# A change to a kernel

A Trainium2 kernel in raw Bass. Each change is traced through the code before it is run; then its result is given, and at the end why.

## The inputs

From the reference program:

~~~python
D_MODEL = 1024
BATCH = 1
SEQ = 512
DEPTH = 1
DEC_BATCH = 1
DEC_SEQ = 32
PAST_LEN = 256
CHUNK = 64
EPS = 1e-6
MLA_HEADS = 8
Q_LORA = 256
KV_LORA = 128
NOPE_DIM = 64
ROPE_DIM = 32
V_DIM = 64
ROPE_THETA = 10000.0
QBLK = 128
GLA_HEADS = 4
GLA_DK = 128
GLA_DV = 256
GATE_RANK = 16
GATE_TEMP = 16.0
GLA_BLOCK = 16
N_GROUPS = 4
EXPERTS_PER_GROUP = 8
N_EXPERTS = 32
TOP_K = 2
EXPERT_FF = 512
ROUTE_BLOCK = 128
IN_SPLITS = (Q_LORA, KV_LORA, ROPE_DIM, GLA_HEADS * GLA_DK, GLA_HEADS * GLA_DK, GLA_HEADS * GLA_DV, GATE_RANK, GLA_HEADS * GLA_DV, D_MODEL, D_MODEL)
IN_COLS = Q_LORA + KV_LORA + ROPE_DIM + 2 * GLA_HEADS * GLA_DK + 2 * GLA_HEADS * GLA_DV + GATE_RANK + 2 * D_MODEL
kernel_name = "streaming_mla_gla_hier_moe"
~~~

The reference program's inputs, by name, type and shape:

~~~text
x_prompt: float32 [1, 512, 1024]
x_sample: float32 [1, 32, 1024]
cache_ckv: float32 [1, 1, 256, 128]
cache_krope: float32 [1, 1, 256, 32]
state_gla: float32 [1, 1, 4, 128, 256]
w_in: float32 [1, 1024, 5552]
g_norm_mix: float32 [1, 1024]
g_qnorm: float32 [1, 256]
w_uq: float32 [1, 256, 768]
g_kvnorm: float32 [1, 128]
w_ukv: float32 [1, 128, 1024]
w_gate2: float32 [1, 16, 512]
b_gate2: float32 [1, 512]
g_gla_norm: float32 [1, 256]
w_branch_a: float32 [1, 512, 1024]
w_branch_b: float32 [1, 1024, 1024]
w_out: float32 [1, 1024, 1024]
g_norm_ffn: float32 [1, 1024]
w_router_group: float32 [1, 1024, 4]
b_router_group: float32 [1, 4]
w_router_expert: float32 [1, 1024, 32]
b_router_expert: float32 [1, 32]
w_exp_gate: float32 [1, 32, 1024, 512]
w_exp_up: float32 [1, 32, 1024, 512]
w_exp_down: float32 [1, 32, 512, 1024]
g_norm_final: float32 [1024]
~~~

## The kernel

This version passes the check below. Parts that the changes do not touch are left out, as marked.

~~~python
from contextlib import ExitStack
import numpy as np
import concourse.bass as bass
from concourse import mybir
ALU = mybir.AluOpType
ACT = mybir.ActivationFunctionType
AX = mybir.AxisListType
F32 = mybir.dt.float32
F32R = mybir.dt.float32r
BF16 = mybir.dt.bfloat16
U32 = mybir.dt.uint32
I32 = mybir.dt.int32
P = 128
D = 1024
SEQ, DEC, PAST = 512, 32, 256
TOK = SEQ + DEC
HALF = TOK // 2
NT = 5
ROWS = [P, P, P, P, DEC]
KD = D // P
EPS = 1e-6
HEADS, Q_LORA, KV_LORA, NOPE, ROPE, VD = 8, 256, 128, 64, 32, 64
QK = NOPE + ROPE
ATT_SCALE = float(1.0 / np.sqrt(QK))
GH, DK, DV, RANK = 4, 128, 256, 16
SUB = 32
GROUPS, PER_GROUP, NE, FF = 4, 8, 32, 512
SLOTS = 64
NMAIN = NE * SLOTS
NOVER = (2 * TOK) // (SLOTS + 1)
# ... lines 31 to 40 left out
CONST_AT = {}
# ... lines 42 to 47 left out
def shape_constants():
    c = np.zeros((P, NCONST), np.float32)
    def put(name, a):
        at, n = CONST_AT[name]
# ... lines 52 to 57 left out
    half = ROPE // 2
# ... lines 59 to 83 left out
WT = weight_tiles()
# ... lines 85 to 87 left out
def outputs():
    o = []
    for n, (k, j) in enumerate(WT):
# ... lines 91 to 95 left out
        if (k, j) == ("gv", 7):
            for c in range(NT):
                if c < 4:
                    o.append(("gr", EARLY_GR + c, WT_INDEX["gr", EARLY_GR + c]))
# ... lines 100 to 106 stand in the diff
for _o, (_k, _j, _w) in enumerate(OUT):
    if _w is not None:
# ... lines 109 to 111 left out
UNITS = [(hp, i, a) for hp in range(HEADS // 2) for i in range(NT) for a in range(2)]
# ... lines 113 to 118 left out
class Steps:
    def __init__(self, eng, sem):
        self.eng, self.sem, self.n = eng, sem, 0
# ... lines 122 to 124 left out
    def settle(self):
        self.eng.wait_ge(self.sem, self.n)
def hT_high(nc, act, i, hTf_ready, hT_hi, hT_f, hT_hi_ready):
    act.wait_ge(hTf_ready, i + 1)
    nc.scalar.copy(hT_hi[:, :, i * P:i * P + ROWS[i]], hT_f[i % 2][:, :, 0:ROWS[i]]).then_inc(hT_hi_ready, 1)
# ... lines 130 to 133 left out
def _build(nc, t, ctx):
    def sem(name):
        return ctx.enter_context(nc.semaphore(name))
    def flat(name):
        return t[name].rearrange("a b c -> (a b) c")
    BASE = 16512
# ... lines 140 to 150 left out
    R = Region(BASE)
    X = R("x_rows", [P, NT, D])
# ... lines 153 to 155 left out
    ones = R("ones", [P, P])
    eps_col = R("eps_col", [P, 1])
    qlow = R("qlow", [1, P], BF16)
    khigh = R("khigh", [1, P], BF16)
    g_mix = R("g_mix", [P, KD])
# ... lines 161 to 169 stand in the diff
    meta = R("meta", [1, NOVER + 1], I32)
    slotU = R("slotU", [P, 2 * NT], U32)
    gate = R("gate", [P, 2, NT])
    RING = R.at
    raw = [R(f"raw{n}", [P, D]) for n in range(NRAW)]
# ... lines 175 to 192 left out
    V = A("V", [P, 7, HEADS * VD])
# ... lines 194 to 248 left out
    YT = MG - 8 * TOK * 4
    assert MG >= MG0
    E_ = Region(YT)
    yT = E_("yT", [P, 8, TOK])
    mg_hi = E_("mg_hi", [P, 8, TOK], F32R)
# ... lines 254 to 260 stand in the diff
    assert W_.at - 16384 <= YT and W_.at <= MG
    K_ = Region(RING)
    xsb = K_("xsb", [P, D])
    xsT = K_("xsT", [P, KD, P])
# ... lines 265 to 272 left out
    def con(name, rows=P):
        at, n = CONST_AT[name]
        return cst[0:rows, at:at + n]
    proj = ctx.enter_context(nc.psum_tensor("proj", [P, 2, 2, 512], F32))
    bank = ctx.enter_context(nc.psum_tensor("bank", [P, 4, 512], F32))
# ... lines 278 to 286 left out
    x_loaded = [sem(f"x_loaded{i}") for i in range(NT)]
    w_loaded = [sem(f"w_loaded{n}") for n in range(NRAW)]
    proj_read = [sem(f"proj_read{n}") for n in range(2)]
# ... lines 290 to 307 left out
    w_split = sem("w_split")
    proj_done = sem("proj_done")
# ... lines 310 to 348 left out
    osq_ready = sem("osq_ready")
    og_ready = sem("og_ready")
# ... lines 351 to 367 stand in the diff
    xs_loaded = sem("xs_loaded")
    xsT_done = sem("xsT_done")
    xsT_copied = sem("xsT_copied")
    more_x = sem("more_x")
    more_w = sem("more_w")
    more_xT = sem("more_xT")
    more_xT_copied = sem("more_xT_copied")
# ... lines 375 to 388 left out
    const_loaded = sem("const_loaded")
    sides_loaded = sem("sides_loaded")
# ... lines 391 to 407 left out
    T_ = Region(RT)
    LG = T_("LG", [P, NT, GROUPS + NE])
    r5 = [T_(f"r5_{n}", [P, NT])[:, :] for n in range(4)]
    rG = T_("rG", [P, NT, GROUPS])[:, :, :]
    rOG = T_("rOG", [P, NT, GROUPS])[:, :, :]
    rPen = T_("rPen", [P, NT, GROUPS])[:, :, :]
    rE = T_("rE", [P, NT, NE])[:, :, :]
# ... lines 415 to 422 left out
    nb = T_("nb", [P, NE])[:, :]
    nb8 = T_("nb8", [P, NE, 8])[:, :, :]
# ... lines 425 to 430 stand in the diff
        def weight_source(n):
            kind, j = WT[n]
            dst = raw[n % NRAW]
            if kind == "kr":
                d3 = dst[:, :].rearrange("p (k c) -> p k c", k=KD)
                src = w_in.rearrange("(k p) c -> p k c", p=P)
# ... lines 437 to 439 left out
            if kind == "uq":
                d4 = dst[:, :].rearrange("p (k h c) -> p k h c", k=2, h=4)
                src = w_uq.rearrange("(k p) (h c) -> p k h c", p=P, c=QK)
# ... lines 443 to 451 left out
        def load_weights(n):
            if n >= NRAW:
                sp.wait_ge(w_split, n - NRAW + 1)
            for dst, src in weight_source(n):
                sp.dma_start(dst, src).then_inc(w_loaded[n % NRAW], 16)
        for i in range(NT):
            sp.dma_start(X[0:ROWS[i], i, :], x_src(i)).then_inc(x_loaded[i], 16)
            if i == 0:
                sp.dma_start(cst[:, :], t["shape_constants"]).then_inc(const_loaded, 16)
                sp.dma_start(g_mix[:, :], t["g_mix_cols"]).then_inc(const_loaded, 16)
# ... lines 462 to 467 stand in the diff
            sp.dma_start(w_kv[:, part * FF:(part + 1) * FF].rearrange("p (h c) -> p h c", c=NOPE),
                         w_ukv.rearrange("p (h t c) -> p t h c", t=2, c=NOPE)[:, part]).then_inc(kv_loaded, 16)
        sp.dma_start(caches[:, 0, :, :], t["cache_ckv"].rearrange("a b (c p) d -> p (a b c) d", p=P)).then_inc(caches_loaded, 16)
# ... lines 471 to 477 stand in the diff
        sp.dma_start(w_rt[:, :, 0:GROUPS], flat("w_router_group").rearrange("(k p) c -> p k c", p=P)).then_inc(sides_loaded, 16)
        sp.dma_start(w_rt[:, :, GROUPS:GROUPS + NE], flat("w_router_expert").rearrange("(k p) c -> p k c", p=P)).then_inc(sides_loaded, 16)
        for n in range(NRAW, len(WT)):
            load_weights(n)
            if n == WT_INDEX["gq", 2]:
                sp.wait_ge(out_copied, 1)
                sp.dma_start(t["ckv_prompt"].rearrange("a b (c p) d -> p (a b c) d", p=P), obuf[:, 0:4, :]).then_inc(lat_stored, 16)
                sp.dma_start(t["ckv_sample"].rearrange("a b p d -> (a b p) d"), obuf[0:DEC, 4, :]).then_inc(lat_stored, 16)
                sp.dma_start(t["krope_prompt"].rearrange("a b (c p) d -> p (a b c) d", p=P), kbuf[:, 0:4, :]).then_inc(lat_stored, 16)
                sp.dma_start(t["krope_sample"].rearrange("a b p d -> (a b p) d"), kbuf[0:DEC, 4, :]).then_inc(lat_stored, 16)
# ... lines 488 to 495 left out
            if n == WT_INDEX["gb", 1]:
                sp.wait_ge(ob_ready, GH)
                for i in range(NT):
                    sp.dma_start(X[0:ROWS[i], i, :], x_src(i)).then_inc(x_loaded[i], 16)
# ... lines 500 to 504 left out
        sp.wait_ge(proj_done, OUT_INDEX["wb", 7] + 1)
        sp.wait_ge(mg_ready, 8)
        for s in range(2):
            for part in range(3):
                if (s, part) == (1, 2):
                    sp.wait_ge(x2_ready, NT)
                load_expert(s, part, s)
        sp.wait_ge(xs_written, 16 * 2 * NT)
        sp.wait_ge(proj_done, len(OUT))
        sp.dma_start(xsb[:, :], xs[0:P, :]).then_inc(xs_loaded, 16)
        with sp.Fori(0, NE // 2 - 1) as q:
            sp.wait_ge(xsT_done, q + 1)
            sp.dma_start(xsb[:, :], xs[bass.ds(q * P + P, P), :]).then_inc(xs_loaded, 16)
            for s in range(2):
                sp.wait_ge(up_done[s], q + 1)
                load_expert(s, 0, q * 2 + 2 + s)
                load_expert(s, 1, q * 2 + 2 + s)
# ... lines 522 to 527 stand in the diff
                e = sp.value_load(meta[0:1, bass.ds(b, 1)], min_val=0, max_val=NE - 1)
# ... lines 529 to 534 left out
        for i in range(NT):
            sp.wait_ge(y_ready, i + 1)
            dst = flat("y_prompt")[i * P:(i + 1) * P, :] if i < 4 else flat("y_sample")
            sp.dma_start(dst, zo[i % 2][0:ROWS[i], :]).then_inc(y_stored[i % 2], 16)
# ... lines 539 to 543 left out
    def _(pool):
        def split(n):
# ... lines 546 to 548 left out
            nc.gpsimd.tensor_tensor(lo[:, 0:c], raw[n % NRAW][:, 0:c], hi[:, 0:c].bitcast(F32),
                                    ALU.subtract).then_inc(w_split, 1)
# ... lines 551 to 556 left out
        for n in range(len(WT)):
# ... lines 558 to 564 left out
            if n == WT_INDEX["uq", 1]:
                pool.wait_ge(zero_set, 1)
                pool.dma_start(xs.rearrange("(p r) d -> p r d", p=P), zero[:, :].unsqueeze(1).to_broadcast([P, NSLOT // P, D]))\
                    .then_inc(xs_zeroed, 16)
                more = ys[NMAIN:NSLOT, :].rearrange("(p r) d -> p r d", p=P)
# ... lines 570 to 576 stand in the diff
                    out=xs[:, :], out_offset=bass.IndirectOffsetOnAxis(ap=slotU[0:ROWS[i], c * NT + i:c * NT + i + 1], axis=0),
                    in_=h2[0:ROWS[i], i, :], in_offset=None).then_inc(xs_written, 16)
        def store(s, row, ready, n, done):
            pool.wait_ge(ready, n)
            for half in range(2):
                pool.dma_start(ys[bass.ds(row, SLOTS), half * FF:(half + 1) * FF],
                               yo[64 * half:64 * half + 64, s, :]).then_inc(done, 16)
        for s in range(2):
            pool.sem_inc(yo_free[s], 1)
        pool.sem_inc(more_free, 1)
        with pool.Fori(0, NE // 2) as q:
            for s in range(2):
                store(s, q * P + s * SLOTS, yo_ready[s], q + 1, ys_stored[s])
# ... lines 590 to 595 stand in the diff
                store(0, b * SLOTS + NMAIN, more_yo, b + 1, more_stored)
                pool.wait_ge(more_stored, b * 32 + 32)
                pool.sem_inc(more_free, 1)
# ... lines 599 to 610 left out
    def _(pe):
        ident = con("ident")
        emitted = [0]
        def take(kind, j):
            o = emitted[0]
            assert OUT[o][:2] == (kind, j), (OUT[o], kind, j)
            emitted[0] += 1
# ... lines 618 to 638 stand in the diff
            if i >= 2:
                pe.wait_ge(hTf_ready, i - 1)
            for k in range(KD):
                at = (k % 4) * P
                mm = pe.transpose(bank[:, 2 * (i % 2) + k // 4, at:at + r], xn[i % 2][0:r, k * P:(k + 1) * P], ident[0:r, 0:r])
# ... lines 644 to 652 left out
        pe.wait_ge(proj_read[1], OUT_INDEX["cq", 1] // 2 + 1)
        pe.wait_ge(proj_read[0], OUT_INDEX["cq", 0] // 2 + 1)
        for half in range(2):
# ... lines 656 to 659 left out
        pe.wait_ge(proj_read[0], OUT_INDEX["kv", 0] // 2 + 1)
        for half in range(2):
# ... lines 662 to 685 left out
        for b in range(7):
            o, slot = take("V", b)
# ... lines 688 to 690 left out
        def keys(hp):
            o, slot = take("K", hp)
# ... lines 693 to 751 left out
        for j in range(4):
# ... lines 753 to 759 stand in the diff
            if c == 4:
# ... lines 761 to 766 left out
        def turn_values(j):
            o = OUT_INDEX["gv", j]
            pe.wait_ge(proj_read[o % 2], o // 2 + 1)
# ... lines 770 to 773 left out
            pe.transpose(bank[0:DEC, 2 + j % 2, 0:P], gvT[j % 2][:, SEQ:TOK], ident).then_inc(gvT_done, 1)
# ... lines 775 to 780 left out
        def decays(c):
            L = ROWS[c]
# ... lines 783 to 791 left out
        for c in range(NT):
            L = ROWS[c]
            exK, exQ2, exKd, exQ1, _ = chunk_views(L, c)
# ... lines 795 to 816 left out
            o, slot = take("og", c)
# ... lines 818 to 832 left out
            o, slot = take("st", c)
# ... lines 834 to 837 left out
            mm.then_inc(proj_done, 1)
        def o_mean(h):
            o, slot = take("om", h)
# ... lines 841 to 845 left out
            mm.then_inc(proj_done, 1)
        for j in range(8):
# ... lines 848 to 856 left out
            if j == 0:
# ... lines 858 to 892 stand in the diff
        pe.matmul(bank[:, 0, 0:NT * NE], con("before"), Mf, start=True, stop=True)
# ... lines 894 to 901 stand in the diff
                          start=(k == 0), stop=(k == KD - 1))
                mm = pe.matmul(proj[64:64 + SLOTS, s, 0, :], xsT[:, k, cols], wu[:, k * FF:(k + 1) * FF],
                               start=(k == 0), stop=(k == KD - 1))
            mm.then_inc(done, 1)
        def turn_hidden(s, done):
# ... lines 907 to 909 left out
            mm.then_inc(done, 1)
        def down(s, wd, done):
# ... lines 912 to 915 left out
            mm.then_inc(done, 1)
        with pe.Fori(0, NE // 2) as q:
# ... lines 918 to 920 left out
            mm.then_inc(xsT_done, 1)
            pe.wait_ge(xsT_copied, q + 1)
# ... lines 923 to 926 left out
            for s in range(2):
# ... lines 928 to 930 left out
                pe.wait_ge(hT2_copied[s], q + 1)
# ... lines 932 to 937 stand in the diff
                pe.wait_ge(more_x, b * 16 + 16)
                for k in range(KD):
                    mm = pe.transpose(bank[:, k // 4, (k % 4) * P:(k % 4 + 1) * P], xsb[:, k * P:(k + 1) * P], ident)
                mm.then_inc(more_xT, 1)
                pe.wait_ge(more_xT_copied, b + 1)
# ... lines 943 to 950 left out
    def _(act):
        step = Steps(act, act_seq)
        need = [0] * NRAW
        def high(n):
# ... lines 955 to 957 left out
            nc.scalar.copy(whi[n % NSPLIT][:, 0:c], raw[n % NRAW][:, 0:c]).then_inc(w_high, 1)
        def out_of(kind, j):
            o = OUT_INDEX[kind, j]
            act.wait_ge(proj_done, o + 1)
            w = OUT[o][2]
            if w is not None and LAST_OUT[w] == o and w + NSPLIT < len(WT):
                high(w + NSPLIT)
            return o, proj[:, o % 2, :, 0:HALF]
        def halves(ap):
            return ap.rearrange("p (a b) -> p a b", a=2)
        def root_mean_square(junk, src, out, done):
            step(nc.scalar.activation(junk, src, ACT.Square, accum_out=out))
            step.settle()
            nc.scalar.activation(out, out, ACT.Sqrt, scale=1.0 / D, bias=eps_col[0:out.shape[0], :]).then_inc(done, 1)
# ... lines 972 to 983 left out
        def output_gate(j):
            o, ps = out_of("gr", j)
            nc.scalar.activation(halves(grs[:, j, :]), ps, ACT.Silu).then_inc(proj_read[o % 2], 1)
        for j in range(2):
            o, ps = out_of("cq", j)
            nc.scalar.copy(halves(cq[:, j, :]), ps)
            nc.scalar.activation(halves(cqs[:, j, :]), ps, ACT.Square).then_inc(proj_read[o % 2], 1)
        o, ps = out_of("kv", 0)
        nc.scalar.copy(halves(kvr[:, :]), ps)
        nc.scalar.activation(halves(kvs[:, :]), ps, ACT.Square).then_inc(proj_read[o % 2], 1)
        o, ps = out_of("kr", 0)
# ... lines 995 to 1004 left out
        for h in range(HEADS):
            o, ps = out_of("uq", h)
            nc.scalar.copy(halves(qT[:, h, :]), ps).then_inc(proj_read[o % 2], 1)
        for b in range(7):
            o, _ = out_of("V", b)
            r = P if b < 6 else DEC
            nc.scalar.copy(V[0:r, b, :], proj[0:r, o % 2, 0, :]).then_inc(proj_read[o % 2], 1)
        def keys(hp):
            o, _ = out_of("K", hp)
# ... lines 1014 to 1017 left out
            for a in range(2):
                last = nc.scalar.copy(kcat[hp % 2][0:NOPE, a, :].rearrange("p (c k) -> p c k", c=2),
# ... lines 1020 to 1023 left out
        def exps(u):
            hp, i, a = UNITS[u]
            r, _, _, n = unit_shape(i)
# ... lines 1027 to 1029 left out
            nc.scalar.activation(prob[u % 3][0:r, 0:n], bank[0:r, u % 2, 0:n], ACT.Exp, bias=stat[0:r, 1, u:u + 1],
                                 scale=ATT_SCALE, accum_out=stat[0:r, 2, u:u + 1]).then_inc(exp_done, 1)
# ... lines 1032 to 1059 left out
        for c in range(NT):
            L = ROWS[c]
# ... lines 1062 to 1064 left out
        for func, scale, bias in ((ACT.Exp, -1.0, 0.0), (ACT.Ln, 1.0, 1.0)):
# ... lines 1066 to 1069 left out
        for j in range(8):
            o, ps = out_of("gv", j)
# ... lines 1072 to 1074 left out
        def copy_decays(c):
            L = ROWS[c]
# ... lines 1077 to 1082 left out
        def exponentials(c):
            L = ROWS[c]
            _, _, _, exQ1, exD = chunk_views(L, c)
# ... lines 1086 to 1095 left out
        for c in range(NT):
            L = ROWS[c]
# ... lines 1098 to 1110 left out
            o, _ = out_of("og", c)
            src = proj[:, o % 2, :, :].rearrange("p a (n l) -> p (a n) l", n=4)[:, :, 0:L]
# ... lines 1113 to 1117 left out
        def o_root(h):
            o, ps = out_of("om", h)
# ... lines 1120 to 1125 left out
        def gate_value(n, kind, j):
            o, ps = out_of(kind, j)
            if j >= 1:
                u = OUT_INDEX[("wa", "wb")[n], j - 1]
                act.wait_ge(proj_read[u % 2], u // 2 + 1)
            nc.scalar.activation(halves(sg[n][:, :]), ps, ACT.Sigmoid).then_inc(proj_read[o % 2], 1)
        ogo = OUT_INDEX["og", 4]
        act.wait_ge(proj_read[ogo % 2], ogo // 2 + 1)
# ... lines 1134 to 1147 left out
        for j in range(8):
            if j:
                gate_value(0, "ga", j)
                out_of("wa", j)
            gate_value(1, "gb", j)
# ... lines 1153 to 1190 stand in the diff
            r = ROWS[i]
            act.wait_ge(comb_done, i + 1)
# ... lines 1193 to 1196 left out
    def _(dve):
        step = Steps(dve, dve_seq)
        v = nc.vector
        def out_of(kind, j):
            o = OUT_INDEX[kind, j]
            dve.wait_ge(proj_done, o + 1)
            return o, proj[:, o % 2, :, 0:HALF]
        def halves(ap):
            return ap.rearrange("p (a b) -> p a b", a=2)
        def inverse(out, root):
            step(v.reciprocal(out, root))
            step.settle()
# ... lines 1209 to 1212 left out
        v.memset(qlow[0:1, 0:64], 1.0)
        v.memset(qlow[0:1, 64:P], 0.0)
# ... lines 1215 to 1220 stand in the diff
        for i in range(NT):
            r = ROWS[i]
            dve.wait_ge(x_rms, i + 1)
# ... lines 1224 to 1230 stand in the diff
                src = bank[:, 2 * (i % 2) + b, :].rearrange("p (k c) -> p k c", k=4)[:, :, 0:r]
                last = v.tensor_tensor(hT_f[i % 2][:, 4 * b:4 * b + 4, 0:r], src,
                                       g_mix[:, 4 * b:4 * b + 4].unsqueeze(2).to_broadcast([P, 4, r]), ALU.mult)
            last.then_inc(hTf_ready, 1)
# ... lines 1235 to 1244 left out
        for dst, c0, n in ((0, 0, SEQ), (SEQ + PAST, SEQ, DEC)):
            last = v.scalar_tensor_tensor(ckvA[:, dst:dst + n], kvr[:, c0:c0 + n], g_kv[:, 0:1], rk[:, c0:c0 + n],
                                          ALU.mult, ALU.mult)
        last.then_inc(ckv_ready, 1)
        o = OUT_INDEX["kr", 0]
        dve.wait_ge(proj_read[o % 2], o // 2 + 1)
        def rotate(src, outs, done):
# ... lines 1252 to 1255 left out
            for dst, c0, n in outs:
                last = v.tensor_tensor(dst, rtmp[64:96, 0, c0:c0 + n], rtmp[64:96, 1, c0:c0 + n], ALU.add)
# ... lines 1258 to 1272 left out
        for n in range(2):
            for a in range(2):
                last = v.tensor_copy(kcat[n][64:96, a, :], kpeA[64:96, :])
# ... lines 1276 to 1280 left out
        def maximum(u):
            hp, i, a = UNITS[u]
            r, _, _, n = unit_shape(i)
# ... lines 1284 to 1287 left out
        def normalise(u):
            hp, i, a = UNITS[u]
            r, _, _, n = unit_shape(i)
# ... lines 1291 to 1295 left out
        def copy_out(w):
            hp, i, _ = UNITS[2 * w]
            r, q0, _, _ = unit_shape(i)
            dve.wait_ge(pv_done, 2 * w + 2)
            src = bank[:, 3, 0:r]
# ... lines 1301 to 1311 left out
        for c in range(NT):
            L = ROWS[c]
# ... lines 1314 to 1323 left out
        def exponents(c):
            L = ROWS[c]
            ns = L // SUB
            exK, exQ2, exKd, _, _ = chunk_views(L, c)
# ... lines 1328 to 1341 left out
        def decayed(c):
            L = ROWS[c]
            ns = L // SUB
            tok = slice(c * P, c * P + L)
            exK, exQ2, exKd, exQ1, _ = chunk_views(L, c)
# ... lines 1347 to 1353 left out
            v.tensor_tensor(exKd, exKd, k, ALU.mult).then_inc(kq_ready, 1)
        def new_state(c):
            _, _, _, _, exD = chunk_views(ROWS[c], c)
            o, _ = out_of("st", c)
# ... lines 1358 to 1361 left out
            else:
                if c == 4:
                    dve.wait_ge(state_loaded, 16)
                for h in range(GH):
                    step(v.scalar_tensor_tensor(state[:, h, :], state[:, h, :], exD[:, h, :], new[:, h, :], ALU.mult, ALU.add))
# ... lines 1367 to 1372 stand in the diff
            L = ROWS[c]
            dve.wait_ge(att_done, c + 1)
            if c:
                dve.wait_ge(attT_done, c)
            v.tensor_tensor(att[0:L, :, 0:L], bank[0:L, 1, :].rearrange("p (h l) -> p h l", h=GH)[:, :, 0:L],
                            con("causal")[0:L, 0:L].unsqueeze(1).to_broadcast([L, GH, L]), ALU.mult).then_inc(att_masked, 1)
# ... lines 1379 to 1382 left out
        def gated_output(h):
            o = OUT_INDEX["om", h]
            r2 = ors[h % 2]
            dve.wait_ge(proj_read[o % 2], o // 2 + 1)
# ... lines 1387 to 1391 left out
            v.tensor_tensor(og, og, grs[:, 2 * h:2 * h + 2, :], ALU.mult).then_inc(og_ready, 1)
        def branch(n, j):
            g = OUT_INDEX[("ga", "gb")[n], j]
            dve.wait_ge(proj_read[g % 2], g // 2 + 1)
            o, ps = out_of(("wa", "wb")[n], j)
            dst = (msum, mtmp)[n]
            v.tensor_tensor(halves(dst[:, :]), ps, halves(sg[n][:, :]), ALU.mult).then_inc(proj_read[o % 2], 1)
            dve.wait_ge(proj_read[o % 2], o // 2 + 1)
# ... lines 1400 to 1405 left out
        for j in range(8):
# ... lines 1407 to 1410 left out
            step.settle()
            step(v.tensor_copy(mg_hi[:, j, :], mtmp[:, :]))
            step.settle()
            v.tensor_tensor(mg_lo[:, j, :], mtmp[:, :], mg_hi[:, j, :].bitcast(F32), ALU.subtract).then_inc(mg_ready, 1)
# ... lines 1415 to 1442 stand in the diff
            return con(name).unsqueeze(1).to_broadcast([P, NT, n])
        def run(ins):
            step(ins)
            step.settle()
        def first_max(out, val, m, iota, n):
            run(v.tensor_tensor(out, val, bc(m, n), ALU.is_equal))
            run(v.tensor_tensor(out, out, row(iota, n), ALU.mult))
            run(v.tensor_reduce(r5[2], out, AX.X, ALU.min))
            run(v.tensor_tensor(out, row(iota, n), bc(r5[2], n), ALU.is_equal))
        G_, E_l = LG[:, :, 0:GROUPS], LG[:, :, GROUPS:]
        run(v.tensor_reduce(r5[0], G_, AX.X, ALU.max))
# ... lines 1454 to 1464 stand in the diff
        run(v.tensor_tensor(rE, rE, rT, ALU.add))
        run(v.tensor_reduce(r5[1], rE, AX.X, ALU.max))
        first_max(O2, rE, r5[1], "iota32", NE)
        v.tensor_tensor(rd, r5[1], r5[0], ALU.subtract).then_inc(rt_exp_in, 1)
        run(v.tensor_tensor(rT, O1, O2, ALU.add))
        v.tensor_tensor(picks[:, :, :], rT, bc(con("valid"), NE), ALU.mult).then_inc(chosen, 1)
# ... lines 1471 to 1490 left out
        end = cum[1]
# ... lines 1492 to 1494 left out
        run(v.tensor_scalar(rT, rank, float(SLOTS), None, ALU.is_ge))
        run(v.tensor_tensor(rT, rT, cum[0].unsqueeze(1).to_broadcast([P, NT, NE]), ALU.mult))
        run(v.tensor_tensor(rank, rank, row("base", NE), ALU.add))
        run(v.tensor_tensor(rank, rank, rT, ALU.add))
# ... lines 1499 to 1516 stand in the diff
            for s in range(2):
                dve.wait_ge(hT2_done[s], q + 1)
                hidden_copy(s, hT2_copied[s])
                dve.wait_ge(down_done[s], q + 1)
# ... lines 1521 to 1529 stand in the diff
                hidden_copy(0, more_hT_copied)
                dve.wait_ge(more_down, b + 1)
                v.tensor_copy(yo[:, 0, :], proj[:, 0, 1, :]).then_inc(more_yo, 1)
        for i in range(NT):
            r = ROWS[i]
            xi = X[0:r, i, :]
            dve.wait_ge(gathered[i % 2], 32 * (i // 2 + 1))
            step(v.scalar_tensor_tensor(xi, zg[2 * (i % 2)][0:r, :], gate[0:r, 0, i:i + 1], xi, ALU.mult, ALU.add))
            step.settle()
            v.scalar_tensor_tensor(xi, zg[2 * (i % 2) + 1][0:r, :], gate[0:r, 1, i:i + 1], xi, ALU.mult, ALU.add).then_inc(comb_done, 1)
            dve.wait_ge(comb_rms, i + 1)
# ... lines 1541 to 1547 stand in the diff
        ("krope_sample", (1, 1, DEC, ROPE)), ("gla_sample", (1, 1, GH, DK, DV))]
def kernel(**inputs):
    import concourse.bacc as bacc
    from concourse.bass_utils import run_bass_kernel_spmd
# ... lines 1552 to 1558 stand in the diff
        t[n] = nc.dram_tensor(f"out_{n}", shape, F32, kind="ExternalOutput").ap()
    build(nc, t)
    r = run_bass_kernel_spmd(nc, [{f"in_{n}": a for n, a in arrays.items()}], core_ids=[0])
    return tuple(r.results[0][f"out_{n}"] for n, _ in OUTS)
~~~

## The check

Each version is built for the chip and then run in the instruction-level simulator with its race detector on. The run must end, and the outputs must be finite and agree with the reference within bounds. A version can fail by a data race, a semaphore race, a deadlock, NaN or inf, wrong values, a read of memory that it has not written, or a refusal by the build. The simulator fills memory that was never written with NaN and refuses most reads of bytes that still belong to an earlier tile.

## Change 1, to the kernel above

~~~diff
--- before.py
+++ after.py
@@ -100,7 +100,7 @@
                 o += [("og", c, None), ("st", c, None)]
             o += [("ga", 0, WT_INDEX["ga", 0]), ("om", 0, None), ("om", 1, None), ("wa", 0, WT_INDEX["wa", 0]),
                   ("om", 2, None), ("om", 3, None)]
-    return o + [("lg", i, None) for i in range(NT)]
+    return o + [("x2", i, None) for i in (1, 2, 4)]
 OUT = outputs()
 OUT_INDEX = {(k, j): n for n, (k, j, _) in enumerate(OUT)}
 LAST_OUT = {}
@@ -161,9 +161,9 @@
     g_q = R("g_q", [P, 2])
     g_kv = R("g_kv", [P, 1])
     g_gla = R("g_gla", [P, 2])
-    g_ffn = R("g_ffn", [P, D])
+    g_ffn = R("g_ffn", [P, KD])
     g_fin = R("g_fin", [P, D])
-    w_rt = R("w_rt", [P, KD, P])
+    w_rt = R("w_rt", [P, KD, 64])
     b_rt = R("b_rt", [P, GROUPS + NE])
     w_g2 = R("w_g2", [RANK + 1, GH * DK])
     st_x = R("st_x", [P, 6, NT])
@@ -254,7 +254,8 @@
     mg_lo = E_("mg_lo", [P, 8, TOK], F32R)
     F_ = Region(MG)
     h2 = F_("h2", [P, NT, D])
-    h2T = F_("h2T", [P, KD, P])
+    lgT = F_("lgT", [64, TOK])
+    F_.at += 4096 - TOK * 4
     RT = F_.at
     W_ = Region(HT)
     we = [[W_(f"we{s}_{n}", [P, 4096]) for n in range(3)] for s in range(2)]
@@ -351,17 +352,23 @@
     ob_high = sem("ob_high")
     ob_ready = sem("ob_ready")
     mg_ready = sem("mg_ready")
-    yrow_done = sem("yrow_done")
+    w_rt_ready = sem("w_rt_ready")
+    x2T_read = sem("x2T_read")
+    logits_done = sem("logits_done")
+    lgT_copied = sem("lgT_copied")
+    lg_done = sem("lg_done")
+    x2_turned = sem("x2_turned")
+    x2_squared = sem("x2_squared")
     x2_ready = sem("x2_ready")
     x2_rms = sem("x2_rms")
+    x2_inv = sem("x2_inv")
     h2_ready = sem("h2_ready")
-    h2T_done = sem("h2T_done")
-    h2T_copied = sem("h2T_copied")
     rt_exp_in = sem("rt_exp_in")
     rt_exp_out = sem("rt_exp_out")
     chosen = sem("chosen")
     ranks_done = sem("ranks_done")
     slots_ready = sem("slots_ready")
+    meta_ready = sem("meta_ready")
     zero_set = sem("zero_set")
     xs_zeroed = sem("xs_zeroed")
     xs_written = sem("xs_written")
@@ -425,6 +432,8 @@
     nbe = T_("nbe", [1, NOVER, NE])[:, :, :]
     bef = T_("bef", [1, NOVER])[:, :]
     assert T_.at <= LAST, T_.at
+    def x2_source(i):
+        return bank[:, 0:2, :] if i in (0, 3) else proj[:, OUT_INDEX["x2", i] % 2, :, :]
     block = ctx.enter_context(nc.Block())
     @block.sync
     def _(sp):
@@ -462,6 +471,7 @@
                 sp.dma_start(g_q[:, :], t["g_q_cols"]).then_inc(const_loaded, 16)
                 sp.dma_start(g_kv[:, :], t["g_kv_cols"]).then_inc(const_loaded, 16)
                 sp.dma_start(g_gla[:, :], t["g_gla_cols"]).then_inc(const_loaded, 16)
+                sp.dma_start(g_ffn[:, :], t["g_ffn_cols"]).then_inc(const_loaded, 16)
         for n in range(NRAW):
             load_weights(n)
         for part in range(2):
@@ -471,7 +481,6 @@
         sp.dma_start(caches[:, 1, :, 64:96], t["cache_krope"].rearrange("a b (c p) d -> p (a b c) d", p=P)).then_inc(caches_loaded, 16)
         sp.dma_start(w_g2[0:RANK, :], flat("w_gate2")).then_inc(sides_loaded, 16)
         sp.dma_start(w_g2[RANK:RANK + 1, :], t["b_gate2"]).then_inc(sides_loaded, 16)
-        sp.dma_start(g_ffn[:, :], t["g_norm_ffn"].to_broadcast([P, D])).then_inc(sides_loaded, 16)
         sp.dma_start(g_fin[:, :], t["g_norm_final"].rearrange("(a d) -> a d", a=1).to_broadcast([P, D])).then_inc(sides_loaded, 16)
         sp.dma_start(b_rt[:, 0:GROUPS], t["b_router_group"].to_broadcast([P, GROUPS])).then_inc(sides_loaded, 16)
         sp.dma_start(b_rt[:, GROUPS:], t["b_router_expert"].to_broadcast([P, NE])).then_inc(sides_loaded, 16)
@@ -522,6 +531,7 @@
                 sp.wait_ge(down_done[s], q + 1)
                 load_expert(s, 2, q * 2 + 2 + s)
         sp.wait_ge(down_done[1], NE // 2)
+        sp.wait_ge(meta_ready, 1)
         n_more = sp.value_load(meta[0:1, NOVER:NOVER + 1], min_val=0, max_val=NOVER)
         with sp.Fori(0, NOVER) as b:
             with sp.If(b < n_more):
@@ -570,7 +580,7 @@
                 pool.dma_start(more, zero[:, :].unsqueeze(1).to_broadcast([P, (NSLOT - NMAIN) // P, D])).then_inc(xs_zeroed, 16)
         pool.wait_ge(xs_zeroed, 32)
         pool.wait_ge(h2_ready, NT)
-        pool.wait_ge(slots_ready, 1)
+        pool.wait_ge(slots_ready, 2)
         for i in range(NT):
             for c in range(2):
                 pool.indirect_dma_start(
@@ -590,6 +600,7 @@
             for s in range(2):
                 pool.wait_ge(ys_stored[s], q * 32 + 32)
                 pool.sem_inc(yo_free[s], 1)
+        pool.wait_ge(meta_ready, 1)
         n_more = pool.value_load(meta[0:1, NOVER:NOVER + 1], min_val=0, max_val=NOVER)
         with pool.Fori(0, NOVER) as b:
             with pool.If(b < n_more):
@@ -618,21 +629,31 @@
             if o >= 2:
                 pe.wait_ge(proj_read[o % 2], o // 2)
             return o, o % 2
+        def add_x(slot, j):
+            for i in range(NT):
+                r = ROWS[i]
+                for half in range(2):
+                    a, b = max(i * P, half * HALF), min(i * P + r, (half + 1) * HALF)
+                    if a < b:
+                        pe.matmul(proj[:, slot, half, a - half * HALF:b - half * HALF], X[0:r, i, j * P:(j + 1) * P],
+                                  ident[0:r, a - i * P:b - i * P], start=False, stop=False)
         def product(kind, j):
             o, slot = take(kind, j)
             n = OUT[o][2]
-            pe.wait_ge(w_split, n + 1)
             hi, lo = whi[n % NSPLIT], wlo[n % NSPLIT]
             nk, rhi, rlo = {"uq": (2, cqn_hi, cqn_lo), "wa": (4, oa_hi, oa_lo), "wb": (8, ob_hi, ob_lo),
                             "wo": (8, mg_hi, mg_lo)}.get(kind, (KD, hT_hi, hT_lo))
             terms = [(k, w, r) for k in range(nk) for w, r in ((hi, rhi), (hi, rlo), (lo, rhi))]
+            pe.wait_ge(w_split, n + 1)
             for m, (k, w, r) in enumerate(terms):
                 at = (k * 4 + j % 4) * P if kind == "uq" else k * P
                 for half in range(2):
                     mm = pe.matmul(proj[:, slot, half, 0:HALF], w[:, at:at + P], r[:, k, half * HALF:(half + 1) * HALF],
                                    start=(m == 0), stop=(m == len(terms) - 1))
+                if kind == "wo" and m == 0:
+                    add_x(slot, j)
             mm.then_inc(proj_done, 1)
-        pe.wait_ge(const_loaded, 80)
+        pe.wait_ge(const_loaded, 96)
         for i in range(NT):
             r = ROWS[i]
             pe.wait_ge(xn_ready, i + 1)
@@ -753,7 +774,7 @@
             product("gq", j)
         for j in range(4):
             product("gk", j)
-        pe.wait_ge(sides_loaded, 128)
+        pe.wait_ge(sides_loaded, 112)
         pe.wait_ge(oa_done, 20)
         for c in range(NT):
             L = ROWS[c]
@@ -858,35 +879,42 @@
                 pe.wait_ge(ob_ready, GH)
             product("wb", j)
         pe.wait_ge(mg_ready, 8)
+        for i in range(NT):
+            pe.wait_ge(x_loaded[i], 32)
+        pe.wait_ge(w_rt_ready, 1)
+        def logits(j):
+            pe.wait_ge(x2T_read, j + 1)
+            for half in range(2):
+                mm = pe.matmul(bank[0:64, 2 + half, 0:HALF], w_rt[:, j, :], yT[:, j, half * HALF:(half + 1) * HALF],
+                               start=(j == 0), stop=(j == KD - 1))
+            if j == KD - 1:
+                mm.then_inc(logits_done, 1)
         for j in range(8):
             product("wo", j)
-        o = OUT_INDEX["wo", 7]
-        pe.wait_ge(proj_read[o % 2], o // 2 + 1)
-        o -= 1
-        pe.wait_ge(proj_read[o % 2], o // 2 + 1)
-        def router(i):
+            if j >= 1:
+                logits(j - 1)
+        logits(7)
+        def x2_rows(i):
             r = ROWS[i]
-            pe.wait_ge(h2_ready, i + 1)
-            if i >= 1:
-                pe.wait_ge(h2T_copied, i)
-            for k in range(KD):
-                mm = pe.transpose(bank[:, 2 + k // 4, (k % 4) * P:(k % 4) * P + r], h2[0:r, i, k * P:(k + 1) * P], ident[0:r, 0:r])
-            mm.then_inc(h2T_done, 1)
-            o, slot = take("lg", i)
-            pe.wait_ge(h2T_copied, i + 1)
-            for k in range(KD):
-                mm = pe.matmul(proj[0:r, slot, 0, 0:P], h2T[:, k, 0:r], w_rt[:, k, :], start=(k == 0), stop=(k == KD - 1))
-            mm.then_inc(proj_done, 1)
+            if i in (0, 3):
+                if i:
+                    pe.wait_ge(x2_ready, 1)
+                out = bank[:, 0:2, :]
+            else:
+                _, slot = take("x2", i)
+                out = proj[:, slot, :, :]
+            for j in range(8):
+                mm = pe.transpose(out[0:r, j // 4, (j % 4) * P:(j % 4 + 1) * P], yT[:, j, i * P:i * P + r], ident)
+            mm.then_inc(x2_turned, 1)
+        for i in range(3):
+            x2_rows(i)
+        pe.wait_ge(lgT_copied, 1)
         for i in range(NT):
             r = ROWS[i]
-            if i >= 1:
-                pe.wait_ge(x2_ready, i)
-            for j in range(8):
-                mm = pe.transpose(bank[0:r, j // 4, (j % 4) * P:(j % 4 + 1) * P], yT[:, j, i * P:i * P + r], ident)
-            mm.then_inc(yrow_done, 1)
-            if i >= 1:
-                router(i - 1)
-        router(NT - 1)
+            mm = pe.transpose(bank[0:r, 2, i * 64:(i + 1) * 64], lgT[:, i * P:i * P + r], ident[0:64, 0:64])
+        mm.then_inc(lg_done, 1)
+        for i in range(3, NT):
+            x2_rows(i)
         pe.wait_ge(chosen, 1)
         pe.wait_ge(x2_ready, NT)
         Mf = picks[:, :, :].rearrange("p i e -> p (i e)")
@@ -894,8 +922,7 @@
         pe.matmul(bank[:, 1, 0:NT * NE], ones[:, :], Mf, start=True, stop=True).then_inc(ranks_done, 1)
         pe.wait_ge(proj_read[0], len([o for o in range(len(OUT)) if o % 2 == 0]))
         pe.wait_ge(proj_read[1], len([o for o in range(len(OUT)) if o % 2 == 1]))
-        pe.wait_ge(slots_ready, 1)
-        pe.wait_ge(h2T_copied, NT)
+        pe.wait_ge(slots_ready, 2)
         def up(s, cols, wg, wu, done):
             for k in range(KD):
                 pe.matmul(proj[0:SLOTS, s, 0, :], xsT[:, k, cols], wg[:, k * FF:(k + 1) * FF],
@@ -932,6 +959,7 @@
                 pe.wait_ge(we_loaded[s][2], q * 16 + 16)
                 down(s, we[s][2], down_done[s])
         pe.wait_ge(yo_ready[0], NE // 2)
+        pe.wait_ge(meta_ready, 1)
         n_more = pe.value_load(meta[0:1, NOVER:NOVER + 1], min_val=0, max_val=NOVER)
         with pe.Fori(0, NOVER) as b:
             with pe.If(b < n_more):
@@ -1153,38 +1181,37 @@
             out_of("wb", j)
         for j in range(8):
             o, ps = out_of("wo", j)
-            nc.scalar.copy(halves(yT[:, j, :]), ps).then_inc(proj_read[o % 2], 1)
-        def h2T_copy(i):
-            act.wait_ge(h2T_done, i + 1)
-            if i >= 1:
-                act.wait_ge(proj_done, OUT_INDEX["lg", i - 1] + 1)
+            nc.scalar.copy(halves(yT[:, j, :]), ps).then_inc(x2T_read, 1)
+            act.wait_ge(x2T_read, j + 1)
+            act.sem_inc(proj_read[o % 2], 1)
+        act.wait_ge(logits_done, 1)
+        nc.scalar.copy(halves(lgT[:, :]), bank[0:64, 2:4, 0:HALF]).then_inc(lgT_copied, 1)
+        for i in range(NT):
             r = ROWS[i]
-            nc.scalar.copy(h2T[:, :, 0:r], bank[:, 2:4, :].rearrange("p a (k l) -> p (a k) l", k=4)[:, :, 0:r]).then_inc(h2T_copied, 1)
+            act.wait_ge(x2_turned, i + 1)
+            step(nc.scalar.activation(h2[0:r, i, :].rearrange("p (a b) -> p a b", a=2), x2_source(i)[0:r], ACT.Square,
+                                      accum_out=st_x[0:r, 1, i:i + 1]))
+            step.settle()
+            act.sem_inc(x2_squared, 1)
+        nc.scalar.activation(st_x[:, 1, :], st_x[:, 1, :], ACT.Sqrt, scale=1.0 / D, bias=eps_col[:, :]).then_inc(x2_rms, 1)
+        act.wait_ge(x2_inv, 1)
         for i in range(NT):
             r = ROWS[i]
             act.wait_ge(x2_ready, i + 1)
-            root_mean_square(h2[0:r, i, :], X[0:r, i, :], st_x[0:r, 1, i:i + 1], x2_rms)
-            if i >= 1:
-                h2T_copy(i - 1)
-        h2T_copy(NT - 1)
+            nc.scalar.mul(h2[0:r, i, :], X[0:r, i, :], st_x[0:r, 4, i:i + 1]).then_inc(h2_ready, 1)
         for n in range(2):
             act.wait_ge(rt_exp_in, n + 1)
             v = (rG, rd)[n]
             nc.scalar.activation(v, v, ACT.Exp).then_inc(rt_exp_out, 1)
-        def xsT_copy(r, done):
-            nc.scalar.copy(xsT[:, :, 0:r], bank[:, 0:2, :].rearrange("p a (k l) -> p (a k) l", k=4)[:, :, 0:r]).then_inc(done, 1)
         with act.Fori(0, NE // 2) as q:
-            act.wait_ge(xsT_done, q + 1)
-            xsT_copy(P, xsT_copied)
             for s in range(2):
                 act.wait_ge(up_done[s], q + 1)
                 nc.scalar.activation(hg[0:SLOTS, s, :], proj[0:SLOTS, s, 0, :], ACT.Silu).then_inc(silu_done[s], 1)
         act.wait_ge(hT2_done[0], NE // 2)
+        act.wait_ge(meta_ready, 1)
         n_more = act.value_load(meta[0:1, NOVER:NOVER + 1], min_val=0, max_val=NOVER)
         with act.Fori(0, NOVER) as b:
             with act.If(b < n_more):
-                act.wait_ge(more_xT, b + 1)
-                xsT_copy(P, more_xT_copied)
                 act.wait_ge(more_up, b + 1)
                 nc.scalar.activation(hg[0:SLOTS, 0, :], proj[0:SLOTS, 0, 0, :], ACT.Silu).then_inc(more_silu, 1)
         for i in range(NT):
@@ -1215,6 +1242,7 @@
         v.memset(khigh[0:1, 0:64], 0.0)
         v.memset(khigh[0:1, 64:P], -BIG)
         v.memset(w_rt[:, :, GROUPS + NE:], 0.0)
+        v.memset(st_x[:, 1, :], 1.0)
         v.memset(caches[:, 1, :, 0:64], 0.0)
         v.memset(caches[:, 1, :, 96:P], 0.0)
         v.memset(glr[0:RANK + 1, :], 1.0).then_inc(consts_set, 1)
@@ -1224,7 +1252,7 @@
             inverse(st_x[0:r, 3, i:i + 1], st_x[0:r, 0, i:i + 1])
             v.tensor_scalar(xn[i % 2][0:r, :], X[0:r, i, :], st_x[0:r, 3, i:i + 1], None, ALU.mult).then_inc(xn_ready, 1)
             dve.wait_ge(xT_ready, i + 1)
-            dve.wait_ge(const_loaded, 80)
+            dve.wait_ge(const_loaded, 96)
             if i >= 2:
                 dve.wait_ge(hT_ready, i - 1)
             for b in range(2):
@@ -1367,6 +1395,9 @@
             step.settle()
             v.nop().then_inc(S_ready, 1)
             dve.sem_inc(proj_read[o % 2], 1)
+        dve.wait_ge(sides_loaded, 112)
+        v.tensor_tensor(w_rt[:, :, :], w_rt[:, :, :], g_ffn[:, :].unsqueeze(2).to_broadcast([P, KD, 64]), ALU.mult)\
+            .then_inc(w_rt_ready, 1)
         exponents(0)
         decayed(0)
         for c in range(NT):
@@ -1415,28 +1446,26 @@
             dve.wait_ge(mg_ready, j + 1)
         dve.wait_ge(proj_done, OUT_INDEX["wo", 7] + 1)
         step(v.memset(LG[:, :, :], 0.0))
-        step.settle()
-        def logits(i):
-            r = ROWS[i]
-            o, _ = out_of("lg", i)
-            v.tensor_tensor(LG[0:r, i, :], proj[0:r, o % 2, 0, 0:GROUPS + NE], b_rt[0:r, :], ALU.add).then_inc(proj_read[o % 2], 1)
-        dve.wait_ge(sides_loaded, 128)
         for i in range(NT):
             r = ROWS[i]
-            dve.wait_ge(yrow_done, i + 1)
-            dve.wait_ge(x_loaded[i], 32)
-            xi = X[0:r, i, :]
-            v.tensor_tensor(xi.rearrange("p (a b) -> p a b", a=2), xi.rearrange("p (a b) -> p a b", a=2), bank[0:r, 0:2, :],
-                            ALU.add).then_inc(x2_ready, 1)
-            dve.wait_ge(x2_rms, i + 1)
-            inverse(st_x[0:r, 4, i:i + 1], st_x[0:r, 1, i:i + 1])
-            v.scalar_tensor_tensor(h2[0:r, i, :], xi, st_x[0:r, 4, i:i + 1], g_ffn[0:r, :], ALU.mult, ALU.mult).then_inc(h2_ready, 1)
-            if i >= 1:
-                logits(i - 1)
-        logits(NT - 1)
-        o = OUT_INDEX["lg", NT - 1]
-        for o in (o, o - 1):
-            dve.wait_ge(proj_read[o % 2], o // 2 + 1)
+            dve.wait_ge(x2_squared, i + 1)
+            v.tensor_copy(X[0:r, i, :].rearrange("p (a b) -> p a b", a=2), x2_source(i)[0:r]).then_inc(x2_ready, 1)
+            if i not in (0, 3):
+                dve.wait_ge(x2_ready, i + 1)
+                dve.sem_inc(proj_read[OUT_INDEX["x2", i] % 2], 1)
+        dve.wait_ge(x2_rms, 1)
+        v.reciprocal(st_x[:, 4, :], st_x[:, 1, :]).then_inc(x2_inv, 1)
+        dve.wait_ge(x2_inv, 1)
+        dve.wait_ge(lg_done, 1)
+        raw_logits = bank[:, 2, 0:NT * 64].rearrange("p (i c) -> p i c", i=NT)[:, :, 0:GROUPS + NE]
+        for r, a, b in ((P, 0, 4), (DEC, 4, 5)):
+            step(v.tensor_tensor(LG[0:r, a:b, :], raw_logits[0:r, a:b], st_x[0:r, 4, a:b].unsqueeze(2).to_broadcast([r, b - a, GROUPS + NE]),
+                                 ALU.mult))
+        step.settle()
+        for r, a, b in ((P, 0, 4), (DEC, 4, 5)):
+            step(v.tensor_tensor(LG[0:r, a:b, :], LG[0:r, a:b, :], b_rt[0:r, :].unsqueeze(1).to_broadcast([r, b - a, GROUPS + NE]),
+                                 ALU.add))
+        step.settle()
         def bc(ap, n):
             return ap.unsqueeze(2).to_broadcast([P, NT, n])
         def row(name, n):
@@ -1454,11 +1483,10 @@
         v.tensor_tensor(rG, G_, bc(r5[0], GROUPS), ALU.subtract).then_inc(rt_exp_in, 1)
         first_max(rOG, G_, r5[0], "iota4", GROUPS)
         run(v.tensor_scalar(rPen, rOG, 1.0, BIG, ALU.subtract, ALU.mult))
-        for i in range(NT):
-            em = rE[:, i, :].rearrange("p (g e) -> p g e", g=GROUPS)
-            src = E_l[:, i, :].rearrange("p (g e) -> p g e", g=GROUPS)
-            run(v.tensor_tensor(em, src, rOG[:, i, :].unsqueeze(2).to_broadcast([P, GROUPS, PER_GROUP]), ALU.mult))
-            run(v.tensor_tensor(em, em, rPen[:, i, :].unsqueeze(2).to_broadcast([P, GROUPS, PER_GROUP]), ALU.add))
+        em = rE.rearrange("p i (g e) -> p i g e", g=GROUPS)
+        run(v.tensor_tensor(em, E_l.rearrange("p i (g e) -> p i g e", g=GROUPS),
+                            rOG.unsqueeze(3).to_broadcast([P, NT, GROUPS, PER_GROUP]), ALU.mult))
+        run(v.tensor_tensor(em, em, rPen.unsqueeze(3).to_broadcast([P, NT, GROUPS, PER_GROUP]), ALU.add))
         run(v.tensor_reduce(r5[0], rE, AX.X, ALU.max))
         first_max(O1, rE, r5[0], "iota32", NE)
         run(v.tensor_scalar(rT, O1, -2.0 * BIG, None, ALU.mult))
@@ -1499,18 +1527,25 @@
         for c, O in enumerate((O1, O2)):
             run(v.tensor_tensor(rT, O, rank, ALU.mult))
             run(v.tensor_reduce(r5[c], rT, AX.X, ALU.add))
-            run(v.tensor_copy(slotU[:, c * NT:(c + 1) * NT], r5[c]))
+            v.tensor_copy(slotU[:, c * NT:(c + 1) * NT], r5[c]).then_inc(slots_ready, 1)
         run(v.tensor_tensor(nbe, end[0:1, :].unsqueeze(1).to_broadcast([1, NOVER, NE]),
                             con("blocks", 1).unsqueeze(2).to_broadcast([1, NOVER, NE]), ALU.is_le))
         run(v.tensor_reduce(bef, nbe, AX.X, ALU.add))
         run(v.tensor_scalar(bef, bef, float(NE - 1), None, ALU.min))
         run(v.tensor_copy(meta[0:1, 0:NOVER], bef))
-        v.tensor_copy(meta[0:1, NOVER:NOVER + 1], end[0:1, NE - 1:NE]).then_inc(slots_ready, 1)
+        v.tensor_copy(meta[0:1, NOVER:NOVER + 1], end[0:1, NE - 1:NE]).then_inc(meta_ready, 1)
         def gated(s, done):
             v.tensor_tensor(hg[0:SLOTS, s, :], hg[0:SLOTS, s, :], proj[64:64 + SLOTS, s, 0, :], ALU.mult).then_inc(done, 1)
         def hidden_copy(s, done):
             v.tensor_copy(hT2[:, s, :, :], bank[:, 2 + s, 0:4 * SLOTS].rearrange("p (k l) -> p k l", k=4)).then_inc(done, 1)
+        def turned_rows(done):
+            for b in range(2):
+                last = v.tensor_tensor(xsT[:, 4 * b:4 * b + 4, :], bank[:, b, :].rearrange("p (k l) -> p k l", k=4),
+                                       g_ffn[:, 4 * b:4 * b + 4].unsqueeze(2).to_broadcast([P, 4, P]), ALU.mult)
+            last.then_inc(done, 1)
         with dve.Fori(0, NE // 2) as q:
+            dve.wait_ge(xsT_done, q + 1)
+            turned_rows(xsT_copied)
             for s in range(2):
                 dve.wait_ge(silu_done[s], q + 1)
                 gated(s, act_done[s])
@@ -1521,9 +1556,12 @@
                 dve.wait_ge(yo_free[s], q + 1)
                 v.tensor_copy(yo[:, s, :], proj[:, s, 1, :]).then_inc(yo_ready[s], 1)
         dve.wait_ge(ys_stored[0], NE // 2 * 32)
+        dve.wait_ge(meta_ready, 1)
         n_more = dve.value_load(meta[0:1, NOVER:NOVER + 1], min_val=0, max_val=NOVER)
         with dve.Fori(0, NOVER) as b:
             with dve.If(b < n_more):
+                dve.wait_ge(more_xT, b + 1)
+                turned_rows(more_xT_copied)
                 dve.wait_ge(more_silu, b + 1)
                 gated(0, more_act)
                 dve.wait_ge(more_hT, b + 1)
@@ -1541,7 +1579,7 @@
             inverse(st_x[0:r, 5, i:i + 1], st_x[0:r, 2, i:i + 1])
             v.scalar_tensor_tensor(zo[i % 2][0:r, :], xi, st_x[0:r, 5, i:i + 1], g_fin[0:r, :], ALU.mult, ALU.mult).then_inc(y_ready, 1)
 INS = ["x_prompt", "x_sample", "cache_ckv", "cache_krope", "state_gla", "w_in", "w_uq", "w_ukv", "w_gate2", "b_gate2",
-       "w_branch_a", "w_branch_b", "w_out", "g_norm_ffn", "w_router_group", "b_router_group", "w_router_expert",
+       "w_branch_a", "w_branch_b", "w_out", "w_router_group", "b_router_group", "w_router_expert",
        "b_router_expert", "w_exp_gate", "w_exp_up", "w_exp_down", "g_norm_final"]
 OUTS = [("y_prompt", (1, SEQ, D)), ("y_sample", (1, DEC, D)), ("ckv_prompt", (1, 1, SEQ, KV_LORA)),
         ("krope_prompt", (1, 1, SEQ, ROPE)), ("gla_prompt", (1, 1, GH, DK, DV)), ("ckv_sample", (1, 1, DEC, KV_LORA)),
@@ -1552,7 +1590,8 @@
     nc = bacc.Bacc("TRN2", target_bir_lowering=False, num_devices=1)
     arrays = {n: np.ascontiguousarray(inputs[n]) for n in INS}
     arrays["shape_constants"] = shape_constants()
-    for n, src in (("g_mix_cols", "g_norm_mix"), ("g_q_cols", "g_qnorm"), ("g_kv_cols", "g_kvnorm"), ("g_gla_cols", "g_gla_norm")):
+    for n, src in (("g_mix_cols", "g_norm_mix"), ("g_q_cols", "g_qnorm"), ("g_kv_cols", "g_kvnorm"), ("g_gla_cols", "g_gla_norm"),
+                   ("g_ffn_cols", "g_norm_ffn")):
         arrays[n] = np.ascontiguousarray(np.asarray(inputs[src]).reshape(-1, P).T)
     t = {n: nc.dram_tensor(f"in_{n}", a.shape, mybir.dt.from_np(a.dtype), kind="ExternalInput").ap() for n, a in arrays.items()}
     for n, shape in OUTS:
~~~

### Trace

1. Hunks in order.
 - OUT tail: five `lg` entries become three `x2` entries (1, 2, 4).
 - `g_ffn` becomes [P, KD], `w_rt` [P, KD, 64]; `h2T` is replaced by `lgT` plus padding.
 - Semaphores: nine added, three removed; `x2_source` added.
 - sp: `g_ffn` now counts on `const_loaded`; a `meta_ready` wait is added.
 - pool: `slots_ready` 2, `meta_ready`.
 - PE: `add_x` inside `wo`; `const_loaded` 96, `sides_loaded` 112; `logits` into banks 2-3; `x2_rows` into banks 0-1 or proj; `lgT` transposes into bank 2.
 - ACT: yT copies count on `x2T_read`; lgT copy, squares, h2; the xsT copies leave ACT.
 - DVE: `st_x` memset, `w_rt` scaling, X copies, logits, batched router mask, `slots_ready` twice, `meta_ready`, `turned_rows`.
 - Host: `g_ffn_cols`.

2. Load counts. `const_loaded`: cst, g_mix, g_q, g_kv, g_gla and g_ffn make 6 x 16 = 96, as PE and DVE wait. `sides_loaded`: w_g2 two, g_fin one, b_rt two, w_rt two, so 7 x 16 = 112. Both counts agree.

3. Space. `lgT` takes 544 x 4 = 2176 bytes and `F_.at += 4096 - TOK * 4` adds 1920, giving 4096, the size of the old h2T (8 x 128 x 4). RT does not move. `g_ffn` and `w_rt` only shrink.

4. Do `lgT`, h2 or LG overwrite mg data still in use? yT is 17408 bytes and ends at MG, so mg_hi and mg_lo lie over h2, lgT and RT. The lgT copy waits `logits_done`, which PE raises after all of `wo`; matmuls complete in program order. The first h2 write waits `x2_turned`, later still, and the LG memset waits `proj_done` past `wo` 7. Each overwrite is ordered.

5. `add_x` by hand. For i=2 (tokens 256 to 383), half 0 gets columns 256:272 with ident columns 0:16, and half 1 gets 0:112 with ident columns 16:128. For i=4, half 1 gets 240:272 with ident 0:32. It runs after m=0, whose `start` covered both halves' 272 columns, so x transposed is added onto an open group; `stop` comes later. Both operands are F32 in SBUF. X is the reloaded copy, by `pe.wait_ge(x_loaded[i], 32)`. X is later overwritten by DVE behind `x2_squared`, itself behind `x2_turned` on PE after `wo`. Order holds.

6. yT and logits. ACT copies yT with `x2T_read`, waits for it, then raises `proj_read`. `logits(j)` waits `x2T_read` j+1. The lhsT is [128, 64], the output [64, 272] in banks 2 and 3, with one group per bank, j=0 starting and j=7 stopping. Earlier readers of these banks: PE passed `mg_ready` 8 for DVE, and `x2T_read` 1 follows ACT's earlier work in its FIFO. The scaled `w_rt` is covered by `w_rt_ready`; columns 36 to 63 come from the early memset.

7. Can the two increments of `proj_read` by different engines be confused? ACT raises it for `wo`; DVE raises it for `x2` entries by `dve.sem_inc(proj_read[...], 1)`. DVE's increment depends on `x2_turned`, which comes after PE's `take` already met ACT's count on that slot. The third `x2` entry reuses the slot of the first and waits for DVE's increment. No confusion arises.

8. x2 trips. i=0 goes to banks 0-1, i=1 and i=2 to proj slots. Then `lgT_copied` and the five transposes of 64 columns (320 in all) into bank 2. i=3 waits `x2_ready` 1 before reusing banks 0-1, and i=4 reuses a proj slot. ACT squares tile i, settles, raises `x2_squared`; DVE then copies. No two engines share a bank here without order. Partitions 32 to 127 of the last statistics column hold 1.0 from the memset, so Sqrt and reciprocal read written data.

9. Router algebra. Logits are x2 times (g x w), scaled by the inverse root, plus bias; h2 now lacks g, and `turned_rows` multiplies xsT by `g_ffn`. The values are the same product. `slots_ready` reaches 2 after both slotU copies, and `meta_ready` follows the meta write.

10. Who raises `proj_done` for the new OUT entries? The removed `router` ended its logits product with `mm.then_inc(proj_done, 1)`, once per `lg` entry. The new `x2_rows` calls `take("x2", i)`, and its only increment is `mm.then_inc(x2_turned, 1)`. `take` moves `emitted` and waits on `proj_read`; it raises nothing. The three entries therefore add nothing to `proj_done`.

11. Who waits for the full count? sp, before the first gathered rows: `sp.wait_ge(proj_done, len(OUT))`, printed, and no hunk alters it. Each earlier output raises `proj_done` once: consumers wait for exactly `o + 1`, and the last, `wo` 7, is at index len(OUT) - 4. So the semaphore ends at len(OUT) - 3. Could a left-out increment make up three? An extra one before `wo` would let the `o + 1` waits pass one product early; after `wo`, all PE code that runs before the expert loop is printed and the only increments are `x2_turned`, `logits_done`, `lg_done` and `ranks_done`. Nothing makes it up.

12. Consequence. sp never issues `sp.dma_start(xsb[:, :], xs[0:P, :]).then_inc(xs_loaded, 16)`. The expert loop's first transposes need xsb, so `xsT_done` stays 0; DVE stands at `dve.wait_ge(xsT_done, q + 1)`, ACT at `up_done`, pool at `yo_ready`. PE's wait for xsb is in left-out lines, but sp is stuck in any case, and it alone stores y.

13. Remaining places. `rE.rearrange` with a 4-D broadcast replaces the per-tile loop with the same elements. Moving the xsT copy to DVE keeps the PSUM read on an engine that may read PSUM. The If-body waits `more_xT` on DVE in place of ACT.

14. Weighing. The buffers, banks and arithmetic checked are ordered. The one fault is a count three short on `proj_done`, met on every schedule once the scatter has finished and before any expert row is loaded. The forecast is a hang with sp waiting at len(OUT).

Verdict before the run: it deadlocks (chance of passing: 4 in 100).

### Result

The version deadlocked.

~~~text
DeadlockException: Deadlock detected!
simulate(): machine quiescent with 28 timeline(s) still parked — deadlock:
  core 0 I-386: parked on SemWait { wait: SyncWait { sync_type: semaphore, id: 144, ant_name: Some("proj_done"), wait_mode: sem_ge_imm, wait_value: Some(104), wait_reg: None }, receive_overhead_ns: 0 }
  core 0 I-5223: parked on SemWait { wait: SyncWait { sync_type: semaphore, id: 209, ant_name: Some("xs_loaded"), wait_mode: sem_ge_reg, wait_value: None, wait_reg: Some("PE_tmp_5220") }, receive_overhead_ns: 29 }
  core 0 I-6177: parked on SemWait { wait: SyncWait { sync_type: semaphore, id: 120, ant_name: Some("up_done0"), wait_mode: sem_ge_reg, wait_value: None, wait_reg: Some("Activation_tmp_6174") }, receive_overhead_ns: 8 }
[cut]
~~~

## Trying a fix

Steps 10 to 12 found this fault. The message's I-386 is parked on `proj_done` for 104, which is `len(OUT)`; by the count of step 11 it stops at 101. PE's I-5223, parked on `xs_loaded`, and ACT's I-6177, on `up_done0`, are consequences. The list is cut. A repair must wait on what `x2_rows` raises: `x2_turned`.

~~~diff
--- before.py
+++ after.py
@@ -520,5 +520,5 @@
                 load_expert(s, part, s)
         sp.wait_ge(xs_written, 16 * 2 * NT)
-        sp.wait_ge(proj_done, len(OUT))
+        sp.wait_ge(x2_turned, NT)
         sp.dma_start(xsb[:, :], xs[0:P, :]).then_inc(xs_loaded, 16)
         with sp.Fori(0, NE // 2 - 1) as q:
~~~

`x2_rows` runs five times and raises `x2_turned` once each, so NT is reached before `chosen` is needed, and sp can load xsb. The wait still follows PE's last product and transpose. No count or space changes. The risk is a second fault behind the hang: the expert loop with `turned_rows` on DVE, the `meta_ready` waits and the final values have not yet been run. The printed order of their waits looks complete, which outweighs the left-out lines. Chance of passing: 85 in 100.

The patched version passed the check.

The run confirms that sp gets past its wait and that the expert loop and final values hold in the simulator; it was not run on a chip. The patch cures the fault and gives nothing up. "A repair must wait on what `x2_rows` raises" is false: the `xs_written` wait already stands behind all five `x2_turned` increments, so dropping the line would also keep the order. "PE's last product and transpose" holds only up to `x2_rows`: rank matmuls and expert transposes come later.

## Why change 1 failed

The deciding rule, that a wait for a count needs increments that add up to at least that count, comes from the code and the message. Before the change each `lg` product raised `proj_done` through `mm.then_inc(proj_done, 1)`, so `len(OUT)` was reached. A chip would be harmed too: the Trainium skill's page on debugging hangs lists unsatisfiable semaphore waits among the causes of a kernel hang.

The trace in hindsight. Steps 10 and 11 decided it, and both hold. Step 12 left PE's wait for `xsb` open as a left-out line; the message settles it as `xs_loaded`, and it shows `up_done0` for ACT as forecast. The printed part of the message does not show the places of DVE and pool. Step 6's claim about earlier readers of banks 2 and 3 rested partly on left-out lines, and the patched version's pass met no fault there.

To carry over. When entries of a list that numbers semaphore increments are replaced, check whether each new entry raises that semaphore, and recount every wait written as the length of the list: the new entries must raise it, or the wait must name a count that is reached, on this or another semaphore, or be dropped where another wait already keeps the order.
